# Short convolution, paged sigmoid attention and two feed-forward blocks with normalization

A Trainium2 kernel in raw Bass, and a series of changes to it. Each change is traced through the code, then its result is given.

The kernel holds 1024 features as eight chunks of 128 partitions over 1056 tokens, cut into three ranges of 352. The sync queue streams weight tiles through two raw slots into a ring of three split slots, and the tensor engine forms each product with a weight tile from three matmuls on high and low parts, accumulating in PSUM. The scalar engine makes high parts, squares, roots and sigmoids, while the vector engine makes low parts, inverts the roots, and adds residuals into x. Tensors have fixed places, and dependencies between queues are ordered by counted semaphores, many of them with bases computed for each phase.

## The inputs

The reference program's inputs, by name, type and shape:

~~~text
x_prompt: float32 [1, 1024, 1024]
x_sample: float32 [8, 4, 1024]
cache_k: float32 [1, 20, 128, 16, 64]
cache_v: float32 [1, 20, 128, 16, 64]
state_conv: float32 [1, 8, 2, 1024]
state_ffn: float32 [2, 8, 2, 2816]
page_table: int32 [8, 2]
norm_mix: float32 [2, 1024]
norm_ffn: float32 [2, 1024]
norm_final: float32 [1024]
w_sc_in: float32 [1, 1024, 3072]
w_sc_dw: float32 [1, 3, 1024]
w_sc_out: float32 [1, 1024, 1024]
w_qkv: float32 [1, 1024, 3072]
w_o: float32 [1, 1024, 1024]
sb_bias: float32 [1, 16]
w_ffn_up: float32 [2, 1024, 5632]
w_ffn_dw: float32 [2, 3, 2816]
b_ffn_dw: float32 [2, 2816]
w_ffn_down: float32 [2, 2816, 1024]
~~~

## The kernel

This version passes the check below. Parts that the changes do not touch are left out, as marked.

~~~python
import concourse.bass as bass
from concourse import mybir
from contextlib import ExitStack
P = 128
D = 1024
KC = D // P
SEQ = 1024
NB, NT = 8, 4
NS = NB * NT
T = SEQ + NS
TJ = 3
TW = T // TJ
F = 2816
FC = F // P
CW = 3
H, DH = 16, 64
PAGES, PG = 2, 128
PAST = PAGES * PG
EPS = 1e-6
MASKED = -1e30
N_SC_IN, N_SC_OUT, N_FFN, N_QKV, N_WO = 3 * KC, KC, 3 * FC, 3 * KC, KC
T_SC_IN = 0
T_SC_OUT = T_SC_IN + N_SC_IN
T_FFN0 = T_SC_OUT + N_SC_OUT
T_QKV = T_FFN0 + N_FFN
T_WO = T_QKV + N_QKV
T_FFN1 = T_WO + N_WO
N_TILES = T_FFN1 + N_FFN
RAW, SPLIT = 2, 3
UNROLL = RAW * SPLIT
PAIRS = FC // 2
FFN_TRIPS = (PAIRS - 1) // 2
FFN_OUT = 4 * PAIRS + KC * PAIRS
TRIP_FILLS = 4 + KC
FULL = {}
FREE = {}
def _count():
    full, free = [0, 0], [0, 0]
    def phase(name, full0, full1, free0=None, free1=None):
        FULL[name] = tuple(full)
        FREE[name] = tuple(free)
        full[0] += full0
        full[1] += full1
        free[0] += full0 if free0 is None else free0
        free[1] += full1 if free1 is None else free1
    phase("sc_in", N_SC_IN // 2 - 1, N_SC_IN // 2, N_SC_IN // 2, N_SC_IN // 2)
    phase("sc_out", KC // 2 - 1, KC // 2, KC // 2, KC // 2)
    phase("ffn0", (FFN_OUT - KC) // 2, (FFN_OUT - KC) // 2)
    phase("wo", KC // 2 - 1, KC // 2, KC // 2, KC // 2)
    phase("ffn1", (FFN_OUT - KC) // 2, (FFN_OUT - KC) // 2)
    phase("end", 0, 0)
_count()
M_SC, M_FFN = 0, (KC, KC + FC)
BLOCKS = TJ * KC
H_SC_IN, H_SC_OUT, H_FFN0, H_QKV, H_WO, H_FFN1 = (BLOCKS * n for n in range(6))
SUMS = (BLOCKS, KC - 1 + TJ, BLOCKS, KC - 1 + TJ, BLOCKS)
SUM_BASE = [sum(SUMS[:n]) for n in range(len(SUMS))]
B_SC_IN, B_SC_OUT, B_FFN0, B_WO, B_FFN1 = 0, TJ, 2 * TJ, 2 * TJ + BLOCKS, 3 * TJ + BLOCKS
TAKEN_FFN0, TAKEN_FFN1 = 0, BLOCKS
RING, MEAN_BANK = 7, 7
FIRST_BANK = [3, 4, 5, 2, 0, 1, 2, 0, 1]
MEANS_IN = ((), (KC * 2 - 2, BLOCKS - 4))
def summed_by(nth, j):
    return SUM_BASE[nth] + (KC * (j + 1) if SUMS[nth] == BLOCKS else KC - 1 + j + 1)
QT = SEQ // P
STEPS = QT
TILE = [QT - 1 - s for s in range(STEPS)]
WIDTH = [P * (i + 1) for i in TILE]
WIDE = [i >= 4 for i in TILE]
N_WIDE = sum(WIDE)
CHUNKS = 3 * TJ
PER_HEAD = 2 * STEPS
PER_TURN = 2 * (STEPS + N_WIDE)
PER_SECOND = 2 * N_WIDE
PER_VALUES = STEPS + N_WIDE
TURN_0, VALUES_0, FIRST_0, OUT_0 = 4, 5, 1, 1
def blocks(s, u):
    return range(4 * u, min(4 * u + 4, TILE[s] + 1))
def turns(s, u, h):
    if s < 0:
        return turns(s + STEPS, u, h) - PER_TURN
    return 2 * (s + sum(WIDE[:s])) + 2 * u + h + 1
def values_done(s, u):
    if s < 0:
        return values_done(s + STEPS, u) - PER_VALUES
    return s + 1 + sum(WIDE[:s + u])
def second_done(s):
    return 2 * sum(WIDE[:s + 1])
def pair_count(pair, more=None):
    if more is None:
        return lambda per, n: pair * per + n
    return lambda per, n: pair * (2 * per) + (more * per + n)
Y_BY_DVE = (0, 0, 5)
def build(nc, x_in, weights, taps_sc, taps_ffn, state_sc, state_ffn, gains, bias_heads, bias_rows,
# ... lines 95 to 97 left out
    ACT, ALU = mybir.ActivationFunctionType, mybir.AluOpType
    ds = bass.ds
    ctx = ExitStack()
    with ctx:
# ... lines 102 to 104 left out
        ctx.enter_context(nc.sbuf_tensor("arena", [P, arena // 4], f32))
        top = [base]
        def at(offset, name, shape, dt):
            return nc.alloc_sbuf_tensor_at(name, shape, dt, offset=offset)
        def size(shape, dt):
            n = 1
            for d in shape[1:]:
                n *= d
            return -(-n * (2 if dt == bf16 else 4) // 32) * 32
        def sb(name, shape, dt=f32):
            t = at(top[0], name, shape, dt)
            top[0] += size(shape, dt)
            assert top[0] <= base + arena, name
            return t
# ... lines 119 to 187 left out
        x_spill = nc.dram_tensor("x_spill", (KC, P, T), f32, kind="Internal").ap()
        bank = [ctx.enter_context(nc.psum_tensor(f"bank{n}", [P, 3 if n < 2 else 2, 512], f32)) for n in range(3)]
        out = [bank[0], bank[1]]
        spare = bank[2]
        def result(s):
            return out[s][:, :, 0:TW]
        score = [out[1][:, 0:2, :].rearrange("p a b -> p (a b)"), spare[:, :, :].rearrange("p a b -> p (a b)")]
        def projected(n):
            return bank[n // 3][:, n % 3, 0:TW]
        def tokens(j):
            return slice(j * TW, (j + 1) * TW)
        turned = [out[0][:, 2, :], out[1][:, 2, :]]
        attended = out[0][:, 1, :]
        o_s = [out[0][:, n, :] for n in range(2)]
        o_turned = [spare[:, n, :] for n in range(2)]
        def sem(name):
            return ctx.enter_context(nc.semaphore(name))
        raw_loaded = [sem(f"raw_loaded{n}") for n in range(RAW)]
        w_high = sem("w_high")
        w_split = sem("w_split")
        w_used = sem("w_used")
        full = [sem("full0"), sem("full1")]
        taken = [sem("taken0"), sem("taken1")]
        x_loaded = [sem(f"x_loaded{f}") for f in range(KC)]
        x_rest = [[sem(f"x_rest{j}{g}") for g in range(2)] for j in range(1, TJ)]
        gain_loaded = sem("gain_loaded")
        squared_rstd = sem("squared_rstd")
        c_scaled = sem("c_scaled")
        y_scaled = sem("y_scaled")
        s_o_rows = sem("s_o_rows")
        s_o_turned = sem("s_o_turned")
        y_gained = sem("y_gained")
        y_by_pool = sem("y_by_pool")
        root_made = sem("root_made")
        mean_full = sem("mean_full")
        block_full = sem("block_full")
        block_taken = sem("block_taken")
        x_added = sem("x_added")
        mixed_made = sem("mixed_made")
        consts = sem("consts")
        state_loaded = sem("state_loaded")
        made = sem("made")
        x_spilled = sem("x_spilled")
# ... lines 231 to 274 left out
        s_turned = sem("s_turned")
        s_wt = sem("s_wt")
        s_full = sem("s_full")
        s_vturned = sem("s_vturned")
        s_vnew = sem("s_vnew")
        s_out = sem("s_out")
        y_made = sem("y_made")
        stored = sem("stored")
        block = ctx.enter_context(nc.Block())
        @block.sync
        def _(sp):
            def load_tile(n, slot):
                sp.wait_ge(w_split, n + 1)
                sp.dma_start(raw[slot][:, :], weights[ds(n, 1), :, :].rearrange("o p n -> p (o n)")).then_inc(raw_loaded[slot], 16)
            sp.sem_inc(w_split, RAW)
            sp.sem_inc(s_scored, 2)
            sp.sem_inc(s_full, 2)
            load_tile(0, 0)
            for f in range(1, KC, 2):
                sp.dma_start(x[:, f, tokens(0)], x_in[f, :, tokens(0)]).then_inc(x_loaded[f], 16)
            for j in range(1, TJ):
                for g in range(2):
                    rows = slice(g * KC // 2, (g + 1) * KC // 2)
                    sp.dma_start(x[:, rows, tokens(j)],
                                 x_in[rows, :, tokens(j)].rearrange("f p t -> p f t")).then_inc(x_rest[j - 1][g], 16)
                if j == 1:
                    load_tile(1, 1)
            sp.dma_start(tap_sc[:, :, :], taps_sc).then_inc(consts, 16)
            sp.dma_start(st_sc[:, :, :, :], state_sc).then_inc(state_loaded, 16)
            sp.dma_start(page_row[:, :], pages).then_inc(page_ids, 16)
            sp.dma_start(tap_ffn[:, :, :], taps_ffn).then_inc(consts, 16)
            sp.dma_start(ident[:, :], ident_in).then_inc(consts, 16)
            sp.dma_start(ident_b[:, :], ident_b_in).then_inc(consts, 16)
            sp.dma_start(diag_b[:, :], mask_diag).then_inc(consts, 16)
            for n in range(2, UNROLL):
                load_tile(n, n % RAW)
            sp.dma_start(new_b[:, :, :], mask_new).then_inc(consts, 16)
            sp.dma_start(bias_h[:, 0, :], bias_heads).then_inc(consts, 16)
            sp.dma_start(bias_r[:, 0:1], bias_rows).then_inc(consts, 16)
            sp.dma_start(st_ffn[:, :, :, :], state_ffn).then_inc(state_loaded, 16)
            early = T_WO + SPLIT + 1
            assert early % UNROLL == 0
            with sp.Fori(1, early // UNROLL) as i:
                for u in range(UNROLL):
                    load_tile(i * UNROLL + u, u % RAW)
            sp.wait_ge(page_ids, 16)
            sp.wait_ge(lin_taken, CHUNKS * KC)
            with sp.Fori(0, 2) as i:
                for pair in range(2):
                    def page(n, g):
                        return sp.value_load(page_row[0:1, ds(i * 8 + n * PAGES + g, 1)],
                                             min_val=0, max_val=cache_k.shape[0] - 1)
                    ids = [page(n, g) for n in (2 * pair, 2 * pair + 1) for g in range(PAGES)]
                    sp.wait_ge(s_scored, i * 2 + (pair + 1))
                    for n in (2 * pair, 2 * pair + 1):
                        for g in range(PAGES):
                            sp.dma_start(page_k[n][:, :, g, :],
                                         cache_k[ds(ids[n % 2 * PAGES + g], 1), :, :, :].rearrange("o p c t -> p (o c) t")).then_inc(page_k_in[n], 16)
                    sp.wait_ge(s_full, i * 2 + (pair + 1))
                    for n in (2 * pair, 2 * pair + 1):
                        for g in range(PAGES):
                            sp.dma_start(page_v[n][:, g, :],
                                         cache_v[ds(ids[n % 2 * PAGES + g], 1), :, :].rearrange("o p n -> p (o n)")).then_inc(page_v_in[n], 16)
            rest = N_TILES - early
            with sp.Fori(0, rest // UNROLL) as i:
                for u in range(UNROLL):
                    load_tile(i * UNROLL + (early + u), u % RAW)
# ... lines 342 to 366 left out
        def _(pe):
            def three(o, w, c0, hi, lo, first, last, counts=False):
                mm = nc.tensor.matmul(o, w_hi[w][:, c0:c0 + P], hi, start=first, stop=False)
                if counts:
                    mm.then_inc(w_used, 1)
                nc.tensor.matmul(o, w_hi[w][:, c0:c0 + P], lo, start=False, stop=False)
                return nc.tensor.matmul(o, w_lo[w][:, c0:c0 + P], hi, start=False, stop=last)
            def mean_of(nth, j, n):
                pe.wait_ge(summed, summed_by(nth, j))
                nc.tensor.matmul(projected(n), mean[:, :], total[:, tokens(j)], start=True, stop=True).then_inc(mean_full, 1)
            def means(nth):
                for j in range(2):
                    mean_of(nth, j, 6 + j)
            def last_mean(nth):
                pe.wait_ge(root_made, TJ * nth + 1)
                mean_of(nth, 2, 6)
            def linear(tile, ring, s, fill):
                pe.wait_ge(w_split, tile + (RAW + 1))
                pe.wait_ge(taken[s], fill + 1)
                for k in range(KC):
                    for j in range(TJ):
                        mm = three(out[s][:, j, 0:TW], ring, k * P, h_hi[:, k, tokens(j)],
                                   h_lo[:, k, tokens(j)], k == 0, k == KC - 1, k == j == 0)
                mm.then_inc(full[s], 1)
            def first_linear(tile, s, fill, h_base):
                pe.wait_ge(w_split, tile + (RAW + 1))
                pe.wait_ge(taken[s], fill + 1)
                for j in range(TJ):
# ... lines 395 to 398 left out
                mm.then_inc(full[s], 1)
            def last_linear(tile, s, fill):
                pe.wait_ge(w_split, tile + (RAW + 1))
                pe.wait_ge(taken[s], fill + 1)
                for j in range(TJ):
# ... lines 404 to 407 left out
            def tiles_of(name, tile0, h_base):
                for k in range(KC):
# ... lines 410 to 413 left out
                    elif k == KC - 1:
                        last_linear(tile0 + k, s, fill)
                    else:
                        linear(tile0 + k, (tile0 + k) % SPLIT, s, fill)
            def up(tile, ring0, k0, name, trip, h_base=None, norm=None):
                for n in range(4):
                    s = (k0 + n + 1) % 2
                    fill = trip * TRIP_FILLS + (FREE[name][s] + (k0 + n) // 2)
                    if n == 0 and h_base is not None:
                        first_linear(tile, s, fill, h_base)
                        means(norm)
                    else:
                        linear(tile + n, (ring0 + n) % SPLIT, s, fill)
                    if n == 1 and norm is not None:
                        last_mean(norm)
            def down(tile, ring0, k0, name, trip, slot, group, early_release):
                order = [(f, kk) for f in range(KC) for kk in range(2)]
                if early_release:
                    order[-4:] = [(KC - 2, 0), (KC - 1, 0), (KC - 2, 1), (KC - 1, 1)]
                release = (KC - 2, 1) if early_release else (KC - 1, 1)
                for f, kk in order:
                    s = (k0 + f + 1) % 2
                    if f == 0:
                        pe.wait_ge(w_split, tile + (RAW + 1 + kk))
                        pe.wait_ge(a_ready, group * 2 + (3 + kk))
                    if kk == 0:
                        pe.wait_ge(taken[s], trip * TRIP_FILLS + (FREE[name][s] + (k0 + f) // 2 + 1))
                    for j in range(TJ):
                        mm = three(out[s][:, j, 0:TW], (ring0 + kk) % SPLIT, f * P,
                                   a_hi[:, slot, kk, j * TW:(j + 1) * TW],
                                   a_lo[:, slot, kk, j * TW:(j + 1) * TW], kk == 0, kk == 1,
                                   j == 0 and (f, kk) in (order[0], release))
                    if kk == 1:
                        mm.then_inc(full[s], 1)
            def last_down(tile, name_after, group, base, nth, mean_after):
                for kk in range(2):
                    pe.wait_ge(w_split, tile + (RAW + 1 + kk))
                    pe.wait_ge(a_ready, group * 2 + (3 + kk))
                for s in range(2):
                    pe.wait_ge(taken[s], FREE[name_after][s] + 1)
                for c in range(BLOCKS):
                    j, f = c // KC, c % KC
                    if c >= RING:
                        pe.wait_ge(block_taken, base + c - RING + 1)
                    for kk in range(2):
                        mm = three(projected(c % RING), (tile + kk) % SPLIT, f * P, a_hi[:, 0, kk, tokens(j)],
                                   a_lo[:, 0, kk, tokens(j)], kk == 0, kk == 1,
                                   (c, kk) in ((0, 0), (BLOCKS - 1, 1)))
                    mm.then_inc(block_full, 1)
                    if c in mean_after:
                        mean_next(nth, mean_after.index(c))
            def mean_next(nth, j):
                if j:
                    pe.wait_ge(root_made, TJ * nth + j)
                mean_of(nth, j, MEAN_BANK)
            def ffn(layer):
                name = f"ffn{layer}"
                t0 = (T_FFN0, T_FFN1)[layer]
                g0 = layer * PAIRS
                up(t0, t0, 0, name, 0, (H_FFN0, H_FFN1)[layer], (1, 3)[layer])
                for i in range(FFN_TRIPS):
                    for n in range(2):
                        r0 = t0 + 4 + 6 * n
                        k0 = 4 + (4 + KC) * n
                        up(i * 12 + r0, r0, k0, name, i)
                        down(i * 12 + (r0 + 4), r0 + 4, k0 + 4, name, i, n, i * 2 + (g0 + n), n == 1)
                last = 4 + 6 * (PAIRS - 1)
                last_down(t0 + last, ("wo", "end")[layer], g0 + PAIRS - 1, (TAKEN_FFN0, TAKEN_FFN1)[layer], (2, 4)[layer],
                          MEANS_IN[layer])
            pe.wait_ge(made, 1)
            def sc_in(trip):
                for n in range(6):
                    s = (n + 1) % 2
                    tile, fill = trip * 6 + n, trip * 3 + (FREE["sc_in"][s] + n // 2)
                    if tile == 0:
                        first_linear(tile, s, fill, H_SC_IN)
                    elif tile == N_SC_IN - 1:
                        last_linear(tile, s, fill)
                    else:
                        linear(tile, n % SPLIT, s, fill)
                    if tile == 1:
                        means(0)
                        last_mean(0)
            for i in range(KC // 2):
                sc_in(i)
            tiles_of("sc_out", T_SC_OUT, H_SC_OUT)
            ffn(0)
            def scores(count, s, par):
                i, width = TILE[s], WIDTH[s]
                pe.wait_ge(keep_done, count(PER_HEAD, 2 * s + 2))
                for n0 in range(0, width, 512):
                    n1 = min(n0 + 512, width)
                    for h in range(2):
                        rows = slice(DH * h, DH * h + DH)
                        nc.tensor.matmul(score[h][:, n0:n1], q_t[par][rows, i * P:(i + 1) * P],
                                         k_t[par][rows, n0:n1], start=True, stop=n1 < width)
                for h in range(2):
                    nc.tensor.matmul(score[h][:, width - P:width], ident_b[:, :], diag_b[:, :],
                                     start=False, stop=True).then_inc(scored, 1)
            def project(count, n, bank_n, half=None, h_base=None):
                w, j = n // TJ, n % TJ
                ring = (T_QKV + w) % SPLIT
                for k in range(KC) if half is None else range(half * KC // 2, (half + 1) * KC // 2):
                    if k == 0 and j == 0:
                        pe.wait_ge(w_split, count(3, T_QKV + w + (RAW + 1)))
                    if h_base is not None:
                        pe.wait_ge(h_ready, h_base + j * KC + k + 1)
                    mm = three(projected(bank_n), ring, k * P, h_hi[:, k, j * TW:(j + 1) * TW],
                               h_lo[:, k, j * TW:(j + 1) * TW], k == 0, k == KC - 1, j == k == 0)
                    if k == KC - 1:
                        mm.then_inc(lin_full, 1)
            def turn(count, s, u):
                for h in range(2):
                    if u == 0:
                        pe.wait_ge(weighed, count(PER_HEAD, 2 * s + h + 2))
                    if u == 1:
                        pe.wait_ge(first_copied, count(PER_HEAD, 2 * s + h + 1 + FIRST_0))
                    elif s == 0:
                        pe.wait_ge(v_ready, count(2, 2))
                    elif WIDE[s - 1]:
                        pe.wait_ge(second_copied, count(PER_SECOND, second_done(s - 1) - 1 + h))
                    else:
                        pe.wait_ge(first_copied, count(PER_HEAD, 2 * (s - 1) + h + 1 + FIRST_0))
                    for b in blocks(s, u):
# ... lines 538 to 540 left out
            def turn_v(count):
                pe.wait_ge(lin_taken, count(CHUNKS, CHUNKS))
                pe.wait_ge(first_copied, count(PER_HEAD, FIRST_0))
                for b in range(QT):
                    mm = nc.tensor.transpose(turned[b // 4][:, b % 4 * P:(b % 4 + 1) * P],
                                             v_t[:, b * P:(b + 1) * P], ident[:, :])
                mm.then_inc(v_turned, 1)
            def values(count, s, u):
                i = TILE[s]
                if u == 0:
                    pe.wait_ge(first_copied, count(PER_HEAD, 2 * s + 2 + FIRST_0))
                    if s == 0:
                        pe.wait_ge(att_out, count(2, OUT_0))
                    elif s == 4:
                        pe.wait_ge(att_out, count(2, 1 + OUT_0))
                else:
                    pe.wait_ge(second_copied, count(PER_SECOND, second_done(s)))
                w = (w_first, w_second)[u]
                for b in blocks(s, u):
                    for h in range(2):
                        cols = slice(DH * h, DH * h + DH)
                        mm = nc.tensor.matmul(attended[cols, i % 4 * P:(i % 4 + 1) * P], v_rows[:, b, cols],
                                              w[h][:, b - 4 * u, :], start=b == 0, stop=b == i)
                mm.then_inc(pv_done, 1)
            def attend(count, after, par):
                for s in range(STEPS):
                    if s + 1 < STEPS:
                        scores(count, s + 1, par)
                    elif after is not None:
                        pe.wait_ge(lin_taken, after(CHUNKS, 2 * TJ))
                        scores(after, 0, 1 - par)
                    if s == 0:
                        turn_v(count)
                    elif WIDE[s - 1]:
                        values(count, s - 1, 1)
                    if after is not None:
                        pe.wait_ge(lin_taken, after(CHUNKS, s))
                        project(after, s, 0, 0)
                        if s == STEPS - 1:
                            project(after, s, 0, 1)
                    turn(count, s, 0)
                    if after is not None:
                        if s == STEPS - 1:
                            pe.wait_ge(lin_taken, after(CHUNKS, STEPS))
                            project(after, STEPS, 0)
                        else:
                            project(after, s, 0, 1)
                    values(count, s, 0)
                    if WIDE[s]:
                        turn(count, s, 1)
            first = pair_count(0)
            for n in range(CHUNKS):
                if n < 6:
                    pe.wait_ge(block_taken, TAKEN_FFN0 + BLOCKS - RING + (FIRST_BANK[n] - 3) % RING + 1)
                else:
                    pe.wait_ge(lin_taken, n - 3 + 1)
                project(first, n, FIRST_BANK[n], None, H_QKV if n < TJ else None)
                if 1 <= n <= TJ:
                    mean_next(2, n - 1)
                if n == 2 * TJ:
                    pe.wait_ge(lin_taken, 2 * TJ)
                    scores(first, 0, 0)
            for pair in range(KC - 1):
                attend(pair_count(pair), pair_count(pair + 1), pair % 2)
            attend(pair_count(KC - 1), None, 1)
            pe.wait_ge(att_out, 2 * KC + OUT_0)
            pe.wait_ge(keep_done, PER_HEAD * KC + 2)
            pe.wait_ge(v_copied, KC)
            for c in range(KC):
                mm = nc.tensor.transpose(score[1][0:NS, c * P:(c + 1) * P], v_s[:, c, :], ident[:, :])
            mm.then_inc(s_vturned, 1)
            def sample_scores(bp):
# ... lines 613 to 631 left out
            def sample_turn(bp):
                pe.wait_ge(s_weighed, bp + 1)
                w = beta_s[bp % 2]
                for g in range(PAGES):
                    nc.tensor.transpose(out[1][:, 2, g * P:(g + 1) * P], w[:, g * P:(g + 1) * P], ident[:, :])
                nc.tensor.transpose(out[1][0:NS, 2, PAST:PAST + P], w[:, PAST:PAST + NS],
                                    ident[:, :]).then_inc(s_turned, 1)
# ... lines 639 to 663 left out
            pe.wait_ge(s_vnew, 1)
            for bp in range(NB // 2):
                if bp + 1 < NB // 2:
                    sample_scores(bp + 1)
                if bp:
                    sample_out(bp - 1)
                sample_turn(bp)
                sample_values(bp)
            sample_out(NB // 2 - 1)
            pe.wait_ge(s_out, NB // 2 + 1)
            tiles_of("wo", T_WO, H_WO)
            ffn(1)
            mean_next(4, 2)
        @block.scalar
        def _(act):
            def act_op(o, i, func=ACT.Copy, **kw):
                return nc.scalar.activation(o, i, func, **kw)
            act.dma_start(gain[:, :, :], gains).then_inc(gain_loaded, 16)
            for f in range(0, KC, 2):
                act.dma_start(x[:, f, tokens(0)], x_in[f, :, tokens(0)]).then_inc(x_loaded[f], 16)
            act.sem_inc(convolved, 2)
            def high(nth, f, j):
                act_op(h_hi[:, f, tokens(j)], x[:, f, tokens(j)], scale=gain[:, nth, f:f + 1]).then_inc(h_high, 1)
            def square_block(nth, f, j, nth_square):
                if nth_square >= 2:
                    act.wait_ge(summed, SUM_BASE[nth] + nth_square - 1)
                act_op(square[f % 2][:, tokens(j)], x[:, f, tokens(j)], ACT.Square).then_inc(squared, 1)
            def root(nth, j, n):
                act.wait_ge(mean_full, TJ * nth + j + 1)
                act_op(total[:, tokens(j)], projected(n), ACT.Sqrt, bias=eps[:, 0:1]).then_inc(root_made, 1)
            def roots(nth):
                for j in range(TJ):
                    root(nth, j, 6 + j % 2)
            def first_norm():
                act.preload_act_table(ACT.Sqrt)
                for j in range(TJ):
                    for f in range(KC):
                        act.wait_ge(x_loaded[f] if j == 0 else x_rest[j - 1][2 * f // KC], 16)
                        high(0, f, j)
                for j in range(TJ):
                    for f in range(KC):
                        square_block(0, f, j, KC * j + f)
                roots(0)
            def norm_of_projection(nth, name, base):
                act.preload_act_table(ACT.Sqrt)
                for f in range(KC - 1):
                    s = (f + 1) % 2
                    act.wait_ge(taken[s], FREE[name][s] + f // 2 + 2)
                    if f >= 2:
                        act.wait_ge(summed, SUM_BASE[nth] + f - 1)
                    act_op(square[f % 2][:, :], x[:, f, :], ACT.Square).then_inc(squared, 1)
                for j in range(TJ):
                    act.wait_ge(block_full, base + j + 1)
                    for f in range(KC - 1):
                        high(nth, f, j)
                    act.wait_ge(x_added, TJ * (nth // 2) + j + 1)
                    high(nth, KC - 1, j)
                    square_block(nth, KC - 1, j, KC - 1)
                roots(nth)
            def norm_of_ffn():
                act.preload_act_table(ACT.Sqrt)
                for c in range(BLOCKS):
                    j, f = c // KC, c % KC
                    act.wait_ge(block_taken, TAKEN_FFN0 + c + 1)
                    high(2, f, j)
                for j in range(TJ):
                    for f in range(KC):
                        square_block(2, f, j, KC * j + f)
                    if j:
                        root(2, j - 1, MEAN_BANK)
                root(2, TJ - 1, MEAN_BANK)
            def final_norm():
                act.preload_act_table(ACT.Sqrt)
                for c in range(BLOCKS):
                    j, f = c // KC, c % KC
                    act.wait_ge(block_taken, TAKEN_FFN1 + c + 1)
                    square_block(4, f, j, c)
                    act_op(y_rows[:, f, tokens(j)], x[:, f, tokens(j)], scale=gain[:, 4, f:f + 1]).then_inc(y_gained, 1)
                    if c in (2 * KC, BLOCKS - 2):
                        root(4, int(c > 2 * KC), MEAN_BANK)
                root(4, 2, MEAN_BANK)
            def split_mixed(ready):
                for j in range(TJ):
                    for f in range(KC):
                        ready(f, j)
                        act_op(h_hi[:, f, tokens(j)], mixed[:, f, tokens(j)]).then_inc(h_high, 1)
            def samples(m, par, states, kept):
                tokens = ext[par][:, CW - 1 + SEQ:CW - 1 + T].rearrange("p (b t) -> p b t", t=NT)
                act_op(smp[par][:, :, CW - 1:], tokens).then_inc(smp_full, 1)
                act_op(smp[par][:, :, 0:CW - 1], states).then_inc(smp_full, 1)
                act_op(kept[:, 0:CW - 1], ext[par][:, SEQ:SEQ + CW - 1]).then_inc(smp_full, 1)
                act_op(kept[:, CW - 1:].rearrange("p (b t) -> p b t", t=CW - 1),
                       tokens[:, :, NT - CW + 1:]).then_inc(smp_full, 1)
            def ffn_chunk(m, par, chunk, layer, k, trip, slot, group):
                name = f"ffn{layer}"
                s = (k + 1) % 2
                act.wait_ge(taken[s], trip * TRIP_FILLS + (FREE[name][s] + k // 2 + 2))
                samples(m, par, st_ffn[:, ds(chunk + layer * FC, 1), :, :].rearrange("p o b t -> p (o b) t"),
                        new_ffn[:, ds(chunk, 1), :].rearrange("p o t -> p (o t)"))
                act_op(bias_now[par][:, :], tap_ffn[:, ds(chunk + layer * FC, 1), CW:CW + 1].rearrange("p o t -> p (o t)")
                       ).then_inc(bias_set, 1)
                act.wait_ge(bias_set, m - (KC - 1))
# ... lines 766 to 771 left out
                act_op(a_hi[:, slot, par, :], y[par][:, :]).then_inc(a_high, 1)
            def ffn(layer):
                name = f"ffn{layer}"
                m0 = M_FFN[layer]
                for p in range(2):
                    ffn_chunk(m0 + p, p, p, layer, 2 * p, 0, 0, None)
                with act.Fori(0, FFN_TRIPS) as i:
                    for n in range(2):
                        k0 = (4 + KC) * n + 4
                        for p in range(2):
                            ffn_chunk(i * 4 + (m0 + 2 + 2 * n + p), p, i * 4 + (2 + 2 * n + p), layer,
                                      k0 + 2 * p, i, (n + 1) % 2, i * TRIP_FILLS + (FREE[name][0] + (k0 - 1) // 2 + 2))
                act.wait_ge(smp_full, 4 * (m0 + FC))
                act.dma_start(ffn_out[layer], new_ffn[:, :, :]).then_inc(stored, 16)
            act.wait_ge(gain_loaded, 16)
            act.wait_ge(made, 2)
# ... lines 788 to 806 left out
            def mixed_ready(f, j):
                if f == 0:
                    act.wait_ge(block_full, B_SC_IN + j + 1)
                elif f == KC - 1:
                    act.wait_ge(mixed_made, j + 1)
# ... lines 812 to 821 left out
            def new_tokens(count, dst, src, copied):
                act_op(dst[:, ds(count(1, 0), 1), :].rearrange("p o t -> p (o t)"), src[:, SEQ:T]).then_inc(copied, 1)
            def bias_of(count, par):
                act_op(bias_pair[par][:, :, :], bias_h[:, :, ds(count(2, 0), 2)]).then_inc(pair_bias_set, 1)
                act.wait_ge(pair_bias_set, count(1, 1))
            def store_k(count, par):
                act.wait_ge(lin_taken, count(CHUNKS, TJ))
                act.dma_start(k_out[ds(count(1, 0), 1), :, :].rearrange("o p t -> p (o t)"),
                              k_t[par][:, :]).then_inc(k_stored, 16)
                new_tokens(count, k_s, k_t[par], k_copied)
            def keep_q(count, par):
                act.wait_ge(lin_taken, count(CHUNKS, 2 * TJ))
                new_tokens(count, q_s, q_t[par], q_copied)
            def store_v(count):
                act.wait_ge(lin_taken, count(CHUNKS, CHUNKS))
                act.dma_start(v_out[ds(count(1, 0), 1), :, :].rearrange("o p t -> p (o t)"),
                              v_t[:, :]).then_inc(v_stored, 16)
                new_tokens(count, v_s, v_t, v_copied)
# ... lines 840 to 857 left out
            def take_attended(count, s, u, half):
                act.wait_ge(pv_done, count(PER_VALUES, values_done(s, u) + VALUES_0))
                act_op(mixed[:, ds(count(1, 0), 1), 512 * half:512 * half + 512].rearrange("p o t -> p (o t)"),
                       attended).then_inc(att_out, 1)
# ... lines 862 to 894 left out
            def sample_sigmoids(bp):
                act.wait_ge(s_scored, bp + 3)
                z = out[1][:, bp % 2, 0:PAST + NS]
                act_op(beta_s[bp % 2][:, :], z, ACT.Sigmoid, bias=bias_r[:, 0:1]).then_inc(s_beta, 1)
                act_op(keep_s[bp % 2][:, :], z, ACT.Sigmoid, scale=-1.0, bias=bias_r[:, 1:2]).then_inc(s_keep, 1)
            def sample_rows(bp):
                act.wait_ge(s_full, bp + 3)
                if bp >= 2:
                    act.wait_ge(s_o_turned, bp - 1)
                act_op(o_rows[bp % 2][:, :], o_s[bp % 2]).then_inc(s_o_rows, 1)
# ... lines 905 to 925 left out
        def _(dve):
            V = nc.vector
# ... lines 928 to 945 left out
            def wide(t):
                return t.rearrange("p (a b) -> p a b", a=TJ)
            def low(nth, f, j):
                dve.wait_ge(h_high, H_BASE[nth] + KC * j + f + 1)
                V.scalar_tensor_tensor(h_lo[:, f, tokens(j)], x[:, f, tokens(j)], gain[:, nth, f:f + 1],
                                       h_hi[:, f, tokens(j)].bitcast(f32), ALU.mult, ALU.subtract).then_inc(h_ready, 1)
# ... lines 952 to 959 left out
            def invert(nth, j):
                dve.wait_ge(root_made, TJ * nth + j + 1)
                V.reciprocal(rstd[:, tokens(j)], total[:, tokens(j)]).then_inc(rstd_made, 1)
            def invert_all(nth):
                for j in range(TJ):
                    invert(nth, j)
                dve.wait_ge(rstd_made, TJ * (nth + 1))
            H_BASE = {0: H_SC_IN, 1: H_FFN0, 2: H_QKV, 3: H_FFN1}
# ... lines 968 to 997 left out
            def add_block(base, c):
                j, f = c // KC, c % KC
                dve.wait_ge(block_full, base + c + 1)
                V.tensor_tensor(x[:, f, tokens(j)], x[:, f, tokens(j)], projected(c % RING), ALU.add).then_inc(block_taken, 1)
            def norm_of_ffn():
                for c in range(BLOCKS + 1):
                    if c < BLOCKS:
                        add_block(B_FFN0, c)
                    if c:
                        low(2, (c - 1) % KC, (c - 1) // KC)
                for j in range(TJ):
                    for f in range(KC):
                        sum_block(2, f, j, KC * j + f)
                    if j:
                        invert(2, j - 1)
# ... lines 1013 to 1022 left out
            def split_mixed(h_base, j):
                for f in range(KC):
                    dve.wait_ge(h_high, h_base + KC * j + f + 1)
                    V.tensor_tensor(h_lo[:, f, tokens(j)], mixed[:, f, tokens(j)], h_hi[:, f, tokens(j)].bitcast(f32),
                                    ALU.subtract).then_inc(h_ready, 1)
            def conv(m, par, tap):
# ... lines 1029 to 1033 left out
                for n in range(1, CW):
# ... lines 1035 to 1042 left out
                    if n < CW - 1:
                        last.then_inc(tapped, 1)
                last.then_inc(convolved, 1)
            def ffn_chunk(m, par, chunk, layer, k, trip, slot, between=None):
                name = f"ffn{layer}"
                s = (k + 1) % 2
# ... lines 1049 to 1066 left out
            def add_x(f, name, k, trip):
                s = (k + 1) % 2
                dve.wait_ge(full[s], trip * TRIP_FILLS + (FULL[name][s] + k // 2 + 1))
                xx = x[:, f, :].rearrange("p (a b) -> p a b", a=TJ)
                V.tensor_tensor(xx, xx, result(s), ALU.add).then_inc(taken[s], 1)
            def ffn(layer):
                name = f"ffn{layer}"
                m0 = M_FFN[layer]
                def up(m, chunk, k0, trip, slot, between=None):
                    for p in range(2):
                        ffn_chunk(m + p, p, chunk + p, layer, k0 + 2 * p, trip, slot, between if p else None)
                def down(k0, trip):
                    for f in range(1, KC):
                        add_x(f, name, k0 + f, trip)
# ... lines 1081 to 1092 left out
            dve.wait_ge(squared_rstd, 1)
            def sc_in_chunk(i, n, last=False):
                m = i * 2 + n
                k = 3 * n + 1
# ... lines 1097 to 1150 left out
            def copy_second(count, s):
                n = len(blocks(s, 1))
                dve.wait_ge(pv_done, count(PER_VALUES, values_done(s - 1 if s else 3 - STEPS, 1) + VALUES_0))
                for h in range(2):
                    dve.wait_ge(turn_done, count(PER_TURN, turns(s, 1, h) + TURN_0))
                    V.tensor_copy(w_second[h][:, 0:n, :].rearrange("p a b -> p (a b)"),
                                  turned[h][:, 0:n * P]).then_inc(second_copied, 1)
            def copy_v(count):
                dve.wait_ge(v_turned, count(1, 1))
                for n in range(2):
                    V.tensor_copy(v_rows[:, 4 * n:4 * n + 4, :].rearrange("p a b -> p (a b)"),
                                  turned[n]).then_inc(v_ready, 1)
# ... lines 1163 to 1213 left out
            def sample_q(bp):
                if bp >= 2:
                    dve.wait_ge(s_scored, bp + 1)
                for h in range(2):
# ... lines 1218 to 1221 left out
                    last = V.tensor_copy(o, q)
                last.then_inc(s_set, 1)
            def sample_weigh(bp):
                dve.wait_ge(s_beta, bp + 1)
# ... lines 1226 to 1232 left out
            def sample_copy(bp):
                dve.wait_ge(s_turned, bp + 1)
                V.tensor_copy(w_ts[:, 0:PAGES, :].rearrange("p a b -> p (a b)"), out[1][:, 2, 0:PAST])
                V.tensor_copy(w_ts[0:NS, PAGES, :], out[1][0:NS, 2, PAST:PAST + P]).then_inc(s_wt, 1)
            def sample_take(bp):
                dve.wait_ge(s_o_turned, bp + 1)
                for h in range(2):
# ... lines 1240 to 1242 left out
                    for c in range(KC // 2):
                        last = V.tensor_copy(o[:, c, :, :, :], r[:, c, :, :, 8 * c + 4 * h:8 * c + 4 * h + NT])
                last.then_inc(s_out, 1)
            sample_q(0)
            dve.wait_ge(s_vturned, 1)
# ... lines 1248 to 1274 left out
def kernel(**inputs):
# ... lines 1276 to 1280 left out
    def by_features(v):
        v = v.reshape(v.shape[:-1] + (v.shape[-1] // P, P))
        return np.moveaxis(np.moveaxis(v, -1, 0), -1, 1)
    def tiles(w, order):
        k, n = w.shape
        t = w.reshape(k // P, P, n // P, P).transpose(2, 1, 0, 3).reshape(n // P, P, k)
        return t[order]
# ... lines 1288 to 1290 left out
    qkv = tiles(a["w_qkv"][0], np.stack([KC + chunks, chunks, 2 * KC + chunks], 1).ravel())
    def ffn(layer):
        hidden = np.arange(FC)
        up = tiles(a["w_ffn_up"][layer], np.stack([hidden, FC + hidden], 1).ravel())
# ... lines 1295 to 1312 left out
    arrays = {
# ... lines 1314 to 1321 left out
        "bias_rows": np.tile(np.repeat(a["sb_bias"].reshape(H), NT), 2).reshape(P, 1),
# ... lines 1323 to 1334 left out
    args = {k: nc.dram_tensor(k, v.shape, mybir.dt.from_np(v.dtype), kind="ExternalInput").ap()
            for k, v in arrays.items()}
    args |= {k: nc.dram_tensor(k, shape, mybir.dt.float32, kind="ExternalOutput").ap() for k, shape in outs.items()}
    build(nc, **args)
    got = run_bass_kernel_spmd(nc, [arrays], core_ids=[0]).results[0]
    def by_tokens(v):
        v = v.reshape(D, T).T
        return v[:SEQ], v[SEQ:]
# ... lines 1343 to 1345 left out
    def states(v):
        v = v.transpose(2, 1, 0).reshape((1 + NB) * (CW - 1), -1)
        return v[:CW - 1], v[CW - 1:].reshape(NB, CW - 1, -1)
# ... lines 1349 to 1356 left out
~~~

## The check

Each version is built for the chip and then run in the instruction-level simulator with its race detector on. The run must end, and the outputs must be finite and agree with the reference within bounds. A version can fail by a data race (a PSUM bank conflict among them), a semaphore race, a deadlock, NaN or inf, wrong values, a read of memory that it has not written, or a refusal by the build. The simulator fills memory that was never written with NaN and refuses most reads of bytes that still belong to an earlier tile.

## Change 1, to the kernel above

~~~diff
--- before.py
+++ after.py
@@ -679,8 +679,9 @@
             def act_op(o, i, func=ACT.Copy, **kw):
                 return nc.scalar.activation(o, i, func, **kw)
             act.dma_start(gain[:, :, :], gains).then_inc(gain_loaded, 16)
-            for f in range(0, KC, 2):
-                act.dma_start(x[:, f, tokens(0)], x_in[f, :, tokens(0)]).then_inc(x_loaded[f], 16)
+            for j in range(TJ):
+                for f in range(0, KC, 2):
+                    act.dma_start(x[:, f, tokens(j)], x_in[f, :, tokens(j)]).then_inc(x_loaded[f], 16)
             act.sem_inc(convolved, 2)
             def high(nth, f, j):
                 act_op(h_hi[:, f, tokens(j)], x[:, f, tokens(j)], scale=gain[:, nth, f:f + 1]).then_inc(h_high, 1)
~~~

The scalar queue now loads the even chunks of x for all three token ranges, not only the first, counting every load on x_loaded[f]. Two things are to be checked: whether x_loaded[f] at 16 means that the tokens(0) block of that chunk has landed, and whether every write to the even chunks of x in tokens(1) and tokens(2) is ordered against other writes and the reads in first_norm.

Each even chunk f now has three scalar-queue loads, each ending in `.then_inc(x_loaded[f], 16)`, so that semaphore climbs to 48. No wait separates the loads. The Trainium skill's "DMA: Bandwidth & Descriptors" has each participating engine post its own share, so shares of different loads can make up 16. For even f, x_loaded[f] at 16 does not prove that `tokens(0)` landed.

For j = 1 and g = 0 the sync queue still runs `sp.dma_start(x[:, rows, tokens(j)],` with rows 0:4, which holds chunks 0 and 2. The scalar queue writes x[:, 0, tokens(1)] too. One write counts on x_rest[0][0], the other on x_loaded[0], and neither is preceded by a wait on the other. Sync's earlier `sp.wait_ge(w_split, n + 1)` needs 1 and has its own increment of RAW = 2.

Two transfers on different queues thus write the same block unordered. They are issued before `first_norm` waits, so this race is met first. Both carry the same bytes from `x_in`; the weak wait is what could harm a chip.

Verdict: it fails with a data race.

Result: the version failed with a data race.

~~~text
RaceCondition: Single-core race (core 0)
WRITE(x_49) without proper synchronization with prior op WRITE(x_49) that updates x_loaded0 to 32, but this WRITE only waited on x_loaded0 >= 0. Both are SDMA packets (numbered per (queue, engine) ring, over the whole run, in the order their producers registered them): prior is packets on HWDGE queue of Activation (qActDynamicHW) engines 0,1,2,3,4,5,6,7,8,9,10,11,12,13,14,15 (#5 on engine 0); current is packets on HWDGE queue of SP (qSPDynamicHW) engines 0,1,2,3,4,5,6,7,8,9,10,11,12,13,14,15 (#5 on engine 0): different DMA queues, and nothing but a waited semaphore orders packets across queues [cut]
[cut]
~~~

## Change 2, to the kernel above

This one passes the check and is taken as given; later changes start from it.

~~~diff
--- before.py
+++ after.py
@@ -208,8 +208,7 @@
         w_used = sem("w_used")
         full = [sem("full0"), sem("full1")]
         taken = [sem("taken0"), sem("taken1")]
-        x_loaded = [sem(f"x_loaded{f}") for f in range(KC)]
-        x_rest = [[sem(f"x_rest{j}{g}") for g in range(2)] for j in range(1, TJ)]
+        x_loaded = [[sem(f"x_loaded{j}{f}") for f in range(KC)] for j in range(TJ)]
         gain_loaded = sem("gain_loaded")
         squared_rstd = sem("squared_rstd")
         c_scaled = sem("c_scaled")
@@ -290,14 +289,10 @@
             sp.sem_inc(s_scored, 2)
             sp.sem_inc(s_full, 2)
             load_tile(0, 0)
-            for f in range(1, KC, 2):
-                sp.dma_start(x[:, f, tokens(0)], x_in[f, :, tokens(0)]).then_inc(x_loaded[f], 16)
-            for j in range(1, TJ):
-                for g in range(2):
-                    rows = slice(g * KC // 2, (g + 1) * KC // 2)
-                    sp.dma_start(x[:, rows, tokens(j)],
-                                 x_in[rows, :, tokens(j)].rearrange("f p t -> p f t")).then_inc(x_rest[j - 1][g], 16)
-                if j == 1:
+            for j in range(TJ):
+                for f in range(1, KC, 2):
+                    sp.dma_start(x[:, f, tokens(j)], x_in[f, :, tokens(j)]).then_inc(x_loaded[j][f], 16)
+                if j == 0:
                     load_tile(1, 1)
             sp.dma_start(tap_sc[:, :, :], taps_sc).then_inc(consts, 16)
             sp.dma_start(st_sc[:, :, :, :], state_sc).then_inc(state_loaded, 16)
@@ -679,8 +674,9 @@
             def act_op(o, i, func=ACT.Copy, **kw):
                 return nc.scalar.activation(o, i, func, **kw)
             act.dma_start(gain[:, :, :], gains).then_inc(gain_loaded, 16)
-            for f in range(0, KC, 2):
-                act.dma_start(x[:, f, tokens(0)], x_in[f, :, tokens(0)]).then_inc(x_loaded[f], 16)
+            for j in range(TJ):
+                for f in range(0, KC, 2):
+                    act.dma_start(x[:, f, tokens(j)], x_in[f, :, tokens(j)]).then_inc(x_loaded[j][f], 16)
             act.sem_inc(convolved, 2)
             def high(nth, f, j):
                 act_op(h_hi[:, f, tokens(j)], x[:, f, tokens(j)], scale=gain[:, nth, f:f + 1]).then_inc(h_high, 1)
@@ -698,7 +694,7 @@
                 act.preload_act_table(ACT.Sqrt)
                 for j in range(TJ):
                     for f in range(KC):
-                        act.wait_ge(x_loaded[f] if j == 0 else x_rest[j - 1][2 * f // KC], 16)
+                        act.wait_ge(x_loaded[j][f], 16)
                         high(0, f, j)
                 for j in range(TJ):
                     for f in range(KC):
@@ -718,7 +714,7 @@
                         high(nth, f, j)
                     act.wait_ge(x_added, TJ * (nth // 2) + j + 1)
                     high(nth, KC - 1, j)
-                    square_block(nth, KC - 1, j, KC - 1)
+                    square_block(nth, KC - 1, j, KC - 2)
                 roots(nth)
             def norm_of_ffn():
                 act.preload_act_table(ACT.Sqrt)
~~~

## Change 3, on top of change 2

~~~diff
--- before.py
+++ after.py
@@ -56,7 +56,6 @@
 SUMS = (BLOCKS, KC - 1 + TJ, BLOCKS, KC - 1 + TJ, BLOCKS)
 SUM_BASE = [sum(SUMS[:n]) for n in range(len(SUMS))]
 B_SC_IN, B_SC_OUT, B_FFN0, B_WO, B_FFN1 = 0, TJ, 2 * TJ, 2 * TJ + BLOCKS, 3 * TJ + BLOCKS
-TAKEN_FFN0, TAKEN_FFN1 = 0, BLOCKS
 RING, MEAN_BANK = 7, 7
 FIRST_BANK = [3, 4, 5, 2, 0, 1, 2, 0, 1]
 MEANS_IN = ((), (KC * 2 - 2, BLOCKS - 4))
@@ -208,7 +207,7 @@
         w_used = sem("w_used")
         full = [sem("full0"), sem("full1")]
         taken = [sem("taken0"), sem("taken1")]
-        x_loaded = [[sem(f"x_loaded{j}{f}") for f in range(KC)] for j in range(TJ)]
+        x_loaded = [sem(f"x_loaded{f}") for f in range(KC)]
         gain_loaded = sem("gain_loaded")
         squared_rstd = sem("squared_rstd")
         c_scaled = sem("c_scaled")
@@ -291,7 +290,7 @@
             load_tile(0, 0)
             for j in range(TJ):
                 for f in range(1, KC, 2):
-                    sp.dma_start(x[:, f, tokens(j)], x_in[f, :, tokens(j)]).then_inc(x_loaded[j][f], 16)
+                    sp.dma_start(x[:, f, tokens(j)], x_in[f, :, tokens(j)]).then_inc(x_loaded[f], 16)
                 if j == 0:
                     load_tile(1, 1)
             sp.dma_start(tap_sc[:, :, :], taps_sc).then_inc(consts, 16)
@@ -473,7 +472,7 @@
                         up(i * 12 + r0, r0, k0, name, i)
                         down(i * 12 + (r0 + 4), r0 + 4, k0 + 4, name, i, n, i * 2 + (g0 + n), n == 1)
                 last = 4 + 6 * (PAIRS - 1)
-                last_down(t0 + last, ("wo", "end")[layer], g0 + PAIRS - 1, (TAKEN_FFN0, TAKEN_FFN1)[layer], (2, 4)[layer],
+                last_down(t0 + last, ("wo", "end")[layer], g0 + PAIRS - 1, (B_FFN0, B_FFN1)[layer], (2, 4)[layer],
                           MEANS_IN[layer])
             pe.wait_ge(made, 1)
             def sc_in(trip):
@@ -488,6 +487,7 @@
                         linear(tile, n % SPLIT, s, fill)
                     if tile == 1:
                         means(0)
+                    elif tile == 2:
                         last_mean(0)
             for i in range(KC // 2):
                 sc_in(i)
@@ -586,7 +586,7 @@
             first = pair_count(0)
             for n in range(CHUNKS):
                 if n < 6:
-                    pe.wait_ge(block_taken, TAKEN_FFN0 + BLOCKS - RING + (FIRST_BANK[n] - 3) % RING + 1)
+                    pe.wait_ge(block_taken, B_FFN0 + BLOCKS - RING + (FIRST_BANK[n] - 3) % RING + 1)
                 else:
                     pe.wait_ge(lin_taken, n - 3 + 1)
                 project(first, n, FIRST_BANK[n], None, H_QKV if n < TJ else None)
@@ -676,7 +676,7 @@
             act.dma_start(gain[:, :, :], gains).then_inc(gain_loaded, 16)
             for j in range(TJ):
                 for f in range(0, KC, 2):
-                    act.dma_start(x[:, f, tokens(j)], x_in[f, :, tokens(j)]).then_inc(x_loaded[j][f], 16)
+                    act.dma_start(x[:, f, tokens(j)], x_in[f, :, tokens(j)]).then_inc(x_loaded[f], 16)
             act.sem_inc(convolved, 2)
             def high(nth, f, j):
                 act_op(h_hi[:, f, tokens(j)], x[:, f, tokens(j)], scale=gain[:, nth, f:f + 1]).then_inc(h_high, 1)
@@ -694,7 +694,7 @@
                 act.preload_act_table(ACT.Sqrt)
                 for j in range(TJ):
                     for f in range(KC):
-                        act.wait_ge(x_loaded[j][f], 16)
+                        act.wait_ge(x_loaded[f], 16 * (j + 1))
                         high(0, f, j)
                 for j in range(TJ):
                     for f in range(KC):
@@ -720,7 +720,7 @@
                 act.preload_act_table(ACT.Sqrt)
                 for c in range(BLOCKS):
                     j, f = c // KC, c % KC
-                    act.wait_ge(block_taken, TAKEN_FFN0 + c + 1)
+                    act.wait_ge(block_taken, B_FFN0 + c + 1)
                     high(2, f, j)
                 for j in range(TJ):
                     for f in range(KC):
@@ -732,7 +732,7 @@
                 act.preload_act_table(ACT.Sqrt)
                 for c in range(BLOCKS):
                     j, f = c // KC, c % KC
-                    act.wait_ge(block_taken, TAKEN_FFN1 + c + 1)
+                    act.wait_ge(block_taken, B_FFN1 + c + 1)
                     square_block(4, f, j, c)
                     act_op(y_rows[:, f, tokens(j)], x[:, f, tokens(j)], scale=gain[:, 4, f:f + 1]).then_inc(y_gained, 1)
                     if c in (2 * KC, BLOCKS - 2):
~~~

The TAKEN_FFN bases give way to B_FFN0 and B_FFN1 in the block_taken waits, x_loaded becomes one semaphore per chunk counted across token ranges, and last_mean(0) moves one tile later. Two things are to be checked: whether x_loaded[f] at 16 * (j + 1) means that block j has landed, and whether block_taken reaches each awaited count exactly when the named block has been taken.

Each chunk f gets three loads, one per token range, all on one queue and all ending in `.then_inc(x_loaded[f], 16)`. For f = 0 the scalar queue issues them with no wait on x_loaded[0] between them. A load over 128 partitions runs on 16 engines, and the Trainium skill's "DMA: Bandwidth & Descriptors" says that two transfers in flight on one semaphore can fill each other's count. `act.wait_ge(x_loaded[f], 16 * (j + 1))` with j = 0 asks for 16, which increments of the later loads can supply while part of `tokens(0)` is missing. `high(0, f, j)` may then read a block that has not landed, on a chip as well.

The block_taken bases hold a second fault. Its base for the first FFN was 0 in the version it starts from, and 24 calls of `add_block` bring it to 24 at most. B_FFN0 is 6, so the tensor queue's n = 1 wait is 6 + 24 - 7 + 1 + 1 = 25, while further blocks come from its own later `ffn(1)`. `first_norm` runs long before that, so the ambiguous x_loaded wait is met first.

Verdict: it fails with a semaphore race.

Result: the version failed with a semaphore race.

~~~text
SemaphoreRace: Activation (I-17895) waits for semaphore $109 x_loaded0 >= 16, which can be met by Activation (I-17878) (incremented it to 16) and also by Activation (I-17886) (incremented it to 48): on hardware the wait may pass after either.
~~~

## Change 4, on top of change 2

~~~diff
--- before.py
+++ after.py
@@ -714,7 +714,7 @@
                         high(nth, f, j)
                     act.wait_ge(x_added, TJ * (nth // 2) + j + 1)
                     high(nth, KC - 1, j)
-                    square_block(nth, KC - 1, j, KC - 2)
+                    square_block(nth, KC - 1, j, KC - 1)
                 roots(nth)
             def norm_of_ffn():
                 act.preload_act_table(ACT.Sqrt)
~~~

The last square_block call of each token range in norm_of_projection passes KC - 1 instead of KC - 2, which raises its wait on summed by one. Two things are to be checked: whether the awaited summed count covers the last read of the square buffer that the call overwrites, and whether summed can reach that count without depending on the square that this call produces.

With KC = 8, the call passes nth_square = 7, so `act.wait_ge(summed, SUM_BASE[nth] + nth_square - 1)` asks for the base plus 6: 30 for nth = 1 and 64 for nth = 3. The call writes square[1][:, tokens(j)]. The preceding `for f in range(KC - 1):` filled square[f % 2] at full width, and f = 5 was the last to fill square[1]. SUMS gives this norm KC - 1 + TJ = 10 sums, seven full-width ones and three for the last chunk, so the sum of f = 5 is the sixth. Count 6 covers that read. The three calls write disjoint `tokens(j)` columns, so the same count serves every j.

The six awaited sums read the squares of f = 0 to 5. Each was issued earlier in the scalar queue by `act_op(square[f % 2][:, :], x[:, f, :], ACT.Square).then_inc(squared, 1)`, and so was the seventh, f = 6. The squares of this call feed only sums 8 to 10, the counts that `summed_by` names for the means. The wait therefore asks for nothing that its own square produces. The kernel above, which passes, makes this same call with KC - 1, so the vector queue's sums, which are left out, form no circle with it either.

Verdict: it passes the check.

Result: the version passed the check.
